# A change to a kernel

A Trainium2 kernel in raw Bass. Each change is traced through the code before it is run; then its result is given, and at the end why.

## The inputs

From the reference program:

~~~python
D_MODEL = 1024
BATCH = 1
SEQ = 512
DEPTH = 2
DEC_BATCH = 1
DEC_SEQ = 1024
PAST_LEN = 128
GRID_W = 64
BLOCK = 128
HEAD_DIM = 64
CONV_DIM = D_MODEL // 2
CONV_WIDTH = 31
WIN_HEADS = (D_MODEL // 2) // HEAD_DIM
WIN_KV_HEADS = 2
WINDOW = 128
ROT_DIM_B = HEAD_DIM // 4
ROPE_THETA_B = 500000.0
AX_HEADS = D_MODEL // HEAD_DIM
AX_KV_HEADS = 4
ROPE_THETA_C = 10000.0
N_EXPERTS = 16
D_EXPERT = D_MODEL
CAPACITY_FACTOR = 2
ALPHA = (2 * DEPTH) ** 0.25
BETA = (8 * DEPTH) ** -0.25
N_EVEN = (DEPTH + 1) // 2
N_ODD = DEPTH // 2
AB_Q = WIN_HEADS * HEAD_DIM
AB_KV = WIN_KV_HEADS * HEAD_DIM
AB_IN = 2 * CONV_DIM + AB_Q + 2 * AB_KV
C_Q = AX_HEADS * HEAD_DIM
C_KV = AX_KV_HEADS * HEAD_DIM
C_IN = C_Q + 2 * C_KV
LN_EPS = 1e-5
RMS_EPS = 1e-6
kernel_name = 'hybrid_conv_window_axial_ec_encoder'
_drawn_inputs = setup_inputs
def setup_inputs(seed: int = 0) -> dict:
    key = jax.random.key(seed)
    ks = jax.random.split(key, 24)
    nrm = jax.random.normal
    f32 = jnp.float32
    d = D_MODEL
    return {
        'x_prompt': nrm(ks[0], (BATCH, SEQ, d), f32),
        'x_sample': nrm(ks[1], (DEC_BATCH, DEC_SEQ, d), f32),
        'ab_w_in': nrm(ks[2], (N_EVEN, d, AB_IN), f32) * d ** -0.5,
        'ab_conv_w': nrm(ks[3], (N_EVEN, CONV_WIDTH, CONV_DIM), f32) * CONV_WIDTH ** -0.5,
        'ab_conv_b': nrm(ks[4], (N_EVEN, CONV_DIM), f32) * 0.02,
        'ab_conv_ln_g': 1.0 + 0.02 * nrm(ks[5], (N_EVEN, CONV_DIM), f32),
        'ab_conv_ln_b': 0.02 * nrm(ks[6], (N_EVEN, CONV_DIM), f32),
        'ab_sink': nrm(ks[7], (N_EVEN, WIN_HEADS), f32),
        'ab_w_out': nrm(ks[8], (N_EVEN, CONV_DIM + AB_Q, d), f32) * (CONV_DIM + AB_Q) ** -0.5 * BETA,
        'c_w_in': nrm(ks[9], (N_ODD, d, C_IN), f32) * d ** -0.5,
        'c_q_norm': 1.0 + 0.02 * nrm(ks[10], (N_ODD, HEAD_DIM), f32),
        'c_k_norm': 1.0 + 0.02 * nrm(ks[11], (N_ODD, HEAD_DIM), f32),
        'c_w_out': nrm(ks[12], (N_ODD, C_Q, d), f32) * C_Q ** -0.5 * BETA,
        'ln1_g': 1.0 + 0.02 * nrm(ks[13], (DEPTH, d), f32),
        'ln1_b': 0.02 * nrm(ks[14], (DEPTH, d), f32),
        'moe_router': nrm(ks[15], (DEPTH, d, N_EXPERTS), f32) * d ** -0.5,
        'moe_w_gate': nrm(ks[16], (DEPTH, N_EXPERTS, d, D_EXPERT), f32) * d ** -0.5,
        'moe_w_up': nrm(ks[17], (DEPTH, N_EXPERTS, d, D_EXPERT), f32) * d ** -0.5,
        'moe_w_down': nrm(ks[18], (DEPTH, N_EXPERTS, D_EXPERT, d), f32) * D_EXPERT ** -0.5 * BETA,
        'ln2_g': 1.0 + 0.02 * nrm(ks[19], (DEPTH, d), f32),
        'ln2_b': 0.02 * nrm(ks[20], (DEPTH, d), f32),
    }
def setup_inputs(seed=0):
    import zlib
    import numpy as np
    out = dict(_drawn_inputs(seed))
    spreads = {}
    factors = {'ab_conv_b': 8.0,
     'ab_conv_ln_g': 8.0,
     'ab_conv_ln_b': 8.0,
     'ab_sink': 45.566,
     'c_q_norm': 8.0,
     'c_k_norm': 8.0}
    for name, (base, spread) in spreads.items():
        noise = np.random.default_rng([zlib.crc32(name.encode()), seed]).standard_normal(out[name].shape)
        drawn = base * np.exp(spread * noise) if base else spread * noise
        out[name] = __import__('jax').numpy.asarray(drawn.astype(out[name].dtype))
    for name, factor in factors.items():
        out[name] = (out[name] * factor).astype(out[name].dtype)
    return out
~~~

## The kernel

This version passes the check below. Parts that the changes do not touch are left out, as marked.

~~~python
from contextlib import ExitStack, contextmanager
import numpy as np
import concourse.bass as bass
from concourse import mybir
P = 128
D = 1024
KD = D // P
SEQ = (512, 1024)
GROUP_TILES = tuple(s // P for s in SEQ)
GROUP_FIRST = (0, GROUP_TILES[0])
TILES = sum(GROUP_TILES)
TOK = TILES * P
HALF = 512
DEPTH = 2
DH = 64
CONV = 512
CT = CONV // P
TAPS = 31
WIN_H, WIN_KV = 8, 2
WIN_Q, WIN_KVD = WIN_H * DH, WIN_KV * DH
AB_IN = 2 * CONV + WIN_Q + 2 * WIN_KVD
ROT = DH // 4
AX_H, AX_KV = 16, 4
AX_Q, AX_KVD = AX_H * DH, AX_KV * DH
C_IN = AX_Q + 2 * AX_KVD
GRID_W = 64
EXPERTS = 16
CAP = tuple(2 * s // EXPERTS for s in SEQ)
SLOTS = sum(CAP)
ALPHA = (2 * DEPTH) ** 0.25
SCALE = DH ** -0.5
LN_EPS = 1e-5
RMS_EPS = 1e-6
MASKED = -1.0e30
PROMPT_ROW = 64
SEGMENT_ROW = 32
SEGMENT = tuple(n // 2 for n in SEQ)
STRIP = 32
PICK_ROWS = PROMPT_ROW + SEGMENT_ROW + EXPERTS
# ... lines 40 to 46 stand in the diff
ALU = mybir.AluOpType
ACT = mybir.ActivationFunctionType
AX = mybir.AxisListType
class Steps:
    def __init__(self, eng, sem):
        self.eng, self.sem, self.base, self.here = eng, sem, 0, 0
    def add(self, instruction):
        instruction.then_inc(self.sem, 1)
        self.here += 1
        return self.base + self.here
    def settle(self):
        self.eng.wait_ge(self.sem, self.base + self.here)
    def link(self, instruction):
        self.add(instruction)
        self.settle()
    @contextmanager
    def loop(self, turns, each):
        start = self.base + self.here
        with self.eng.Fori(0, turns) as i:
            self.base, self.here = start + i * each, 0
            yield i
            assert self.here == each, (self.here, each)
        self.base, self.here = start + turns * each, 0
class Tile:
    def __init__(self, i, n):
        self.t, self.pair, self.slot = i * 2 + n, i + n // 2, n % 2
        self.i, self.n = i, n
    def next(self, by=1):
        return Tile(self.i, self.n + by)
def tile_steps(loop, step):
    step(Tile(0, 0), True, True, False, False)
    step(Tile(0, 1), True, True, True, False)
    with loop as i:
        step(Tile(i, 2), True, True, True, True)
        step(Tile(i, 3), True, True, True, True)
    step(Tile(0, TILES - 2), True, True, True, True)
    step(Tile(0, TILES - 1), True, False, True, True)
    step(Tile(0, TILES), False, False, True, True)
    step(Tile(0, TILES + 1), False, False, False, True)
class Core:
    def __init__(self, nc):
        self.nc, self.count, self.stack, self.sems = nc, 0, None, None
    @contextmanager
    def stage(self):
        outer = self.stack, self.sems
        self.sems = []
        with ExitStack() as self.stack:
            yield
            if self.sems:
                self.nc.clear_and_free_semaphores(self.sems)
                self.nc.all_engine_barrier()
        self.stack, self.sems = outer
    def sb(self, name, shape, dt=F32):
        self.count += 1
        return self.stack.enter_context(self.nc.sbuf_tensor(f"{name}_{self.count}", shape, dt))
    def ps(self, name, cols):
        self.count += 1
        return self.stack.enter_context(self.nc.psum_tensor(f"{name}_{self.count}", [P, cols], F32))
    def sem(self, name):
        self.count += 1
        self.sems.append(self.nc.alloc_semaphore(f"{name}_{self.count}"))
        return self.sems[-1]
    def block(self):
        return self.nc.Block()
def next_address(nc):
    return -(-nc.sbuf_base // 32) * 32
def row_broadcast(vector, parts=P):
    return vector.rearrange("(o n) -> o n", o=1).to_broadcast([parts, vector.shape[0]])
def layer_norm_rows(nc, steps, row, out, stats, mv, gain, shift, var_ready, rstd_ready, tile):
    n = row.shape[1] // HALF
    for h in range(n):
        steps.add(nc.vector.bn_stats(stats[:, 6 * h:6 * h + 6], row[:, h * HALF:(h + 1) * HALF]))
    steps.settle()
    nc.vector.memset(mv[:, 2:3], 0.0)
    steps.link(nc.vector.bn_aggr(mv[:, 0:2], stats[:, 0:6 * n]))
    nc.vector.tensor_scalar(mv[:, 2:3], mv[:, 1:2], LN_EPS, None, ALU.add).then_inc(var_ready, 1)
    steps.eng.wait_ge(rstd_ready, tile + 1)
    steps.link(nc.vector.tensor_scalar(out, row, mv[:, 0:1], mv[:, 3:4], ALU.subtract, ALU.mult))
    if shift is None:
        return nc.vector.tensor_tensor(out, out, gain, ALU.mult)
# ... lines 127 to 130 left out
def tap_reach(part, step):
    g = 0 if part[0] < SEQ[0] else 1
    a, b = GROUP_FIRST[g] * P, (GROUP_FIRST[g] + GROUP_TILES[g]) * P
# ... lines 134 to 145 left out
def project_conv_window(c, m, glu, keys, values, cat, taps, conv_b, under_picks, under_cat):
# ... lines 147 to 151 left out
    with c.stage():
# ... lines 153 to 167 left out
        conv = cat[:, 0:CT, :]
        xT_ps, ug_ps, qkv_ps, q_ps, g_ps = c.ps("xT_ps", 1024), c.ps("ug_ps", 1024), c.ps("qkv_ps", 1024), c.ps("q_ps", WIN_Q), c.ps("g_ps", CONV)
        ident_in, taps_in, x_in = c.sem("ident_in"), c.sem("taps_in"), [c.sem("x_in0"), c.sem("x_in1")]
        qkv_in, ug_in = [c.sem(f"qkv_in{k}") for k in range(KD)], [c.sem(f"ug_in{k}") for k in range(KD)]
        qkv_high, qkv_low, ug_high, ug_low = (c.sem(n) for n in ("qkv_high", "qkv_low", "ug_high", "ug_low"))
        xT_done, xh_ready, xl_ready, qkv_done, copied, rotated, qkT_done, qT_ready, k_ready, q_stored = (
            c.sem(n) for n in ("xT_done", "xh_ready", "xl_ready", "qkv_done", "copied", "rotated", "qkT_done", "qT_ready", "k_ready", "q_stored"))
        ug_done, sig_ready, gl_ready, gT_done, glu_ready, dve, tapped, cleared = (
            c.sem(n) for n in ("ug_done", "sig_ready", "gl_ready", "gT_done", "glu_ready", "dve", "tapped", "cleared"))
# ... lines 177 to 180 left out
        with c.block() as block:
# ... lines 182 to 306 left out
            def _(v):
                s = Steps(v, dve)
                done = [0]
                def low_x(t):
                    v.wait_ge(xh_ready, t + 1)
                    nc.vector.tensor_tensor(xl[:, t % 2, :], xT_ps[:], xh[:, t % 2, :].bitcast(F32), ALU.subtract).then_inc(xl_ready, 1)
                def low_ug(k):
                    v.wait_ge(ug_high, k + 1)
                    nc.vector.tensor_tensor(wl[:, k, ug_cols], raw_ug[:, k % 6, :], wh[:, k, ug_cols].bitcast(F32), ALU.subtract).then_inc(ug_low, 1)
# ... lines 316 to 343 left out
                for k in range(KD):
                    v.wait_ge(qkv_high, k + 1)
                    nc.vector.tensor_tensor(wl[:, k, kv_cols], raw_qkv[:, k, :], wh[:, k, kv_cols].bitcast(F32), ALU.subtract).then_inc(qkv_low, 1)
# ... lines 347 to 363 left out
def window_and_taps(c, m, keys, values, glu, cat, taps, conv_b, early, left):
# ... lines 365 to 370 left out
    with c.stage():
# ... lines 372 to 380 left out
        conv = cat[:, 0:CT, :]
        loaded, q_in, weights_in = c.sem("loaded"), [c.sem(f"q_in{u}") for u in range(RING)], c.sem("weights_in")
        scores, masked, bias, expd, inverse, normed, pT_done, pT_act, o_done, oT_out, dve, tapped = (
            c.sem(n) for n in ("scores", "masked", "bias", "expd", "inverse", "normed", "pT_done", "pT_act", "o_done",
# ... lines 385 to 390 left out
        with c.block() as block:
# ... lines 392 to 499 left out
            def _(act):
# ... lines 501 to 517 left out
                def out(t):
                    act.wait_ge(o_done, 2 * t + 2)
                    nc.scalar.activation(cat[:, CT:2 * CT, t * P:(t + 1) * P], o_ps[:].rearrange("p (c n) -> p c n", c=CT), ACT.Copy).then_inc(oT_out, 1)
# ... lines 521 to 529 left out
def norm_channels(c, m, cat, early, wh, wl):
    nc = c.nc
    PAIRS, AHEAD = TILES // 2, 4
    with c.stage():
# ... lines 534 to 538 left out
        ident_in, par_in, const, dve = c.sem("ident_in"), c.sem("par_in"), c.sem("const"), c.sem("dve")
        turned, var_ready, rstd_ready, bias_ready, normed, returned, cat_ready = (
            c.sem(n) for n in ("turned", "var_ready", "rstd_ready", "bias_ready", "normed", "returned", "cat_ready"))
        w_high, w_low = c.sem("w_high"), c.sem("w_low")
        def as_raw(k, view):
            return view.rearrange("p (j n) -> p j n", n=early[k].shape[2])
        with c.block() as block:
# ... lines 546 to 551 left out
            def _(pool):
                pool.memset(half[:], -0.5).then_inc(const, 1)
                pool.wait_ge(const, 1)
                for t in range(TILES):
                    pool.wait_ge(var_ready, t + 1)
                    pool.tensor_tensor(mv[:, t % AHEAD, 3:4], mv[:, t % AHEAD, 2:3], half[:], ALU.pow).then_inc(rstd_ready, 1)
            @block.tensor
            def _(pe):
                def turn(t):
                    if t >= AHEAD:
                        pe.wait_ge(normed, t - AHEAD + 1)
                    for ct in range(CT):
                        last = nc.tensor.transpose(f_ps[t % AHEAD][:, ct * P:(ct + 1) * P], cat[:, ct, t * P:(t + 1) * P], ident[:])
# ... lines 565 to 582 left out
            def _(v):
                s = Steps(v, dve)
                def measure(t):
# ... lines 586 to 591 left out
                    nc.vector.tensor_scalar(of[:, 2:3], of[:, 1:2], LN_EPS, None, ALU.add).then_inc(var_ready, 1)
# ... lines 593 to 596 left out
                def low(k):
                    v.wait_ge(w_high, k + 1)
                    nc.vector.tensor_tensor(as_raw(k, wl[:, k, :]), early[k], as_raw(k, wh[:, k, :]).bitcast(F32), ALU.subtract).then_inc(w_low, 1)
                measure(0)
                measure(1)
                for t in range(TILES):
# ... lines 603 to 605 left out
                    if t >= TILES - KD:
                        low(t - (TILES - KD))
                v.wait_ge(w_low, KD)
            @block.scalar
            def _(act):
# ... lines 611 to 613 left out
                    if t >= 2:
                        act.wait_ge(returned, t - 1)
                    nc.scalar.activation(row[:, t % 2, :], f_ps[t % AHEAD][:], ACT.Identity, bias=of[:, 4:5], scale=of[:, 3:4]).then_inc(normed, 1)
                def silu(pair):
                    act.wait_ge(returned, 2 * pair + 2)
                    for ct in range(CT):
                        last = nc.scalar.activation(cat[:, ct, pair * 2 * P:(pair + 1) * 2 * P], b_ps[pair % 2][:, ct * 2 * P:(ct + 1) * 2 * P], ACT.Silu,
                                                    bias=par[:, 1, ct:ct + 1], scale=par[:, 0, ct:ct + 1])
                    last.then_inc(cat_ready, 1)
                def high(k):
                    nc.scalar.activation(as_raw(k, wh[:, k, :]), early[k], ACT.Copy).then_inc(w_high, 1)
                high(0)
                high(1)
                for t in range(TILES):
                    normalise(t)
                    if t < KD - 2:
                        high(t + 2)
                    if t == 0:
                        act.wait_ge(par_in, 32)
                    if t >= 3 and t % 2:
                        silu((t - 3) // 2)
                silu(PAIRS - 1)
                act.wait_ge(cat_ready, PAIRS)
def out_weight_rows(m, layer, k):
    w_out = m["ab_w_out"][0] if layer == 0 else m["c_w_out"][0]
    heads = [2 * k + side if layer == 0 and k < CT else k // 4 * 8 + side * 4 + k % 4 for side in range(2)]
    return [w_out[head * DH:(head + 1) * DH, :] for head in heads]
def early_weight(keys, k):
    return keys[:, 2 * k:2 * k + 2, 0:SEQ[0]]
class Picks:
    def __init__(self, c):
        self.left = c.sb("left", [PICK_ROWS, 2, SEGMENT[1]])
        self.best, self.where = c.sb("best", [PICK_ROWS, CAP[1]]), c.sb("where", [PICK_ROWS, CAP[1]], U32)
    def clear(self, nc, steps):
        steps.add(nc.vector.memset(self.best[:], 0.0))
        steps.add(nc.vector.memset(self.where[:], 0))
        steps.settle()
        return nc.vector.memset(self.left[:, 0, :], -1.0)
    def place(self, tile):
        g = 0 if tile < GROUP_FIRST[1] else 1
        part, at = divmod((tile - GROUP_FIRST[g]) * P, SEGMENT[g])
        row = (PROMPT_ROW if g == 0 else 0) + part * SEGMENT_ROW
        return self.left[row:row + EXPERTS, 0, at:at + P]
    def round(self, nc, steps, r):
        rows = slice(0, SAMPLE_ROWS if r < SAMPLE_ROUNDS else PICK_ROWS)
        now, eight = self.left[rows, r % 2, :], slice(8 * r, 8 * r + 8)
        steps.link(nc.vector.max(out=self.best[rows, eight], in_=now))
        steps.add(nc.vector.max_index(out=self.where[rows, eight], in_max=self.best[rows, eight], in_values=now))
        if r + 1 < ROUNDS:
            steps.link(nc.vector.match_replace(out=self.left[rows, (r + 1) % 2, :], in_to_replace=self.best[rows, eight], in_values=now, imm_value=-2.0))
        else:
            steps.settle()
def project_out(c, m, layer, early, x_src, cat, picks, spare, wh=None):
    nc = c.nc
    with c.stage():
        EARLY, SPLIT = len(early), wh is not None
        raw = c.sb("w_raw", [P, 2, D]) if EARLY < KD else None
        if not SPLIT:
            wh = c.sb("w_high", [P, KD, D], F32R)
        wl = spare[:, 0:KD * D].rearrange("p (k n) -> p k n", k=KD)
        wr, fold, four = c.sb("router", [P, KD, STRIP]), c.sb("fold", [P, EXPERTS]), c.sb("logits_in_four", [P, P])
        ident = c.sb("ident", [P, P])
        gain, shift = c.sb("gain", [P, D]), c.sb("shift", [P, D])
        ah, al = (spare[:, (KD + 2 * n) * D:(KD + 2 * n + 2) * D].rearrange("p (u k n) -> p u k n", u=2, k=KD) for n in range(2))
        x = c.sb("x", [P, 2, D])
        row = c.sb("row", [P, D])
        stats, mv = c.sb("stats", [P, 12]), c.sb("mv", [P, 4])
        half = c.sb("minus_half", [P, 1])
        x1, ax1 = c.sb("x1", [P, 2, D]), c.sb("ax1", [P, 2, D])
        xT = c.sb("xT", [P, D])
        late = [] if EARLY == KD else [raw[:, 0, :], raw[:, 1, :], x1[:, 0, :], x1[:, 1, :], ax1[:, 0, :], ax1[:, 1, :], row[:], xT[:]]
        def raw_weight(k):
            return early[k] if k < EARLY else late[k - EARLY]
        def as_raw(k, view):
            return view if k >= EARLY else view.rearrange("p (j n) -> p j n", n=early[k].shape[2])
        prob, pr = c.sb("prob", [P, EXPERTS]), c.sb("prob_stats", [P, 4])
        y_ps, t_ps = [c.ps("y_ps0", D), c.ps("y_ps1", D)], c.ps("t_ps", D)
        r_ps, rT_ps = c.ps("r_ps", HALF), c.ps("rT_ps", HALF)
        tables_in, w_in, a_in = c.sem("tables_in"), [c.sem(f"w_in{k}") for k in range(KD)], [c.sem("a_in0"), c.sem("a_in1")]
        w_high, w_low, a_high, a_low = c.sem("w_high"), c.sem("w_low"), c.sem("a_high"), c.sem("a_low")
        y_done, res_done, var_ready, rstd_ready, x1_ready, ax_ready, xT_done, xT_ready, r_done, neg_ready, exp_done, prob_ready, rT_done, aff_ready, dve, const = (
            c.sem(n) for n in ("y_done", "res_done", "var_ready", "rstd_ready", "x1_ready", "ax_ready", "xT_done", "xT_ready", "r_done",
                               "neg_ready", "exp_done", "prob_ready", "rT_done", "aff_ready", "dve", "const"))
        blank, four_done, four_ready = c.sem("blank"), c.sem("four_done"), c.sem("four_ready")
        TABLES = 16 * (4 + P // STRIP)
        four_ps, logits = r_ps[:, 0:P], r_ps[:, 2 * P:2 * P + EXPERTS]
        def row_of(t):
            return (t + GROUP_FIRST[1]) % TILES
        def tile_rows(t):
            return slice(row_of(t) * P, (row_of(t) + 1) * P)
        def steps_of(step):
            for t in range(TILES + 2):
                step(Tile(0, t), t < TILES, t + 1 < TILES, 1 <= t <= TILES, t >= 2)
        x1_out = [c.sem("x1_out0"), c.sem("x1_out1")]
        with c.block() as block:
            @block.sync
            def _(sp):
                def load(a):
                    sp.dma_start(x[:, a.slot, :], x_src[tile_rows(a.t), :]).then_inc(a_in[a.slot], 16)
                for k in range(EARLY, KD):
                    for side, rows in enumerate(out_weight_rows(m, layer, k)):
                        sp.dma_start(raw_weight(k)[DH * side:DH * (side + 1), :], rows).then_inc(w_in[k], 16)
                load(Tile(0, 0))
                sp.dma_start(ident[:], m["ident"]).then_inc(tables_in, 16)
                sp.dma_start(gain[:], row_broadcast(m["ln1_g"][layer])).then_inc(tables_in, 16)
                sp.dma_start(shift[:], row_broadcast(m["ln1_b"][layer])).then_inc(tables_in, 16)
                sp.dma_start(wr[:, :, 0:EXPERTS], m["moe_router"][layer].rearrange("(k p) n -> p k n", p=P)).then_inc(tables_in, 16)
                for strip in range(P // STRIP):
                    sp.dma_start(fold[strip * STRIP:(strip + 1) * STRIP, :], m["ident"][0:STRIP, 0:EXPERTS]).then_inc(tables_in, 16)
                load(Tile(0, 1))
                for t in range(2, TILES):
                    sp.wait_ge(res_done, t + 1)
                    load(Tile(0, t))
            @block.gpsimd
# ... lines 728 to 738 stand in the diff
                    if h == 0 and blocks[0] == 0:
                        pe.wait_ge(a_low, at.t + 1)
                        pe.wait_ge(res_done, at.t + 1)
                    cols = slice(h * HALF, (h + 1) * HALF)
                    for k in blocks:
                        if arriving:
                            pe.wait_ge(w_low, k + 1)
                        for n, (one, other) in enumerate(((ah, wh), (ah, wl), (al, wh))):
                            last = nc.tensor.matmul(y_ps[at.slot][:, cols], one[:, at.slot, k, :], other[:, k, cols],
                                                    start=(k == 0 and n == 0), stop=(k == KD - 1 and n == 2))
                    if h == 1 and blocks[-1] == KD - 1:
                        last.then_inc(y_done, 1)
                def step(at, product, following, normed, routed):
                    before, old = at.next(-1), at.next(-2)
                    arriving = not normed and not SPLIT
                    if product:
                        products(at, 0, arriving, range(0, KD // 2))
                    if routed:
                        if old.t == 0:
                            pe.wait_ge(blank, 1)
                        pe.wait_ge(xT_ready, old.t + 1)
                        pe.wait_ge(prob_ready, old.t + 1)
                        for k in range(KD):
                            strip = k % (P // STRIP)
                            last = nc.tensor.matmul(four_ps[strip * STRIP:(strip + 1) * STRIP, :], wr[:, k, :], xT[:, k * P:(k + 1) * P],
                                                    start=(k < P // STRIP), stop=(k >= KD - P // STRIP))
                        last.then_inc(four_done, 1)
                    if product:
                        products(at, 0, arriving, range(KD // 2, KD))
                    if routed:
                        pe.wait_ge(four_ready, old.t + 1)
                        nc.tensor.matmul(logits, four[:], fold[:], start=True, stop=True).then_inc(r_done, 1)
                    if product:
                        products(at, 1, False, range(0, KD // 2))
                    if normed:
                        pe.wait_ge(tables_in, TABLES)
                        pe.wait_ge(x1_ready, before.t + 1)
                        for k in range(KD):
                            last = nc.tensor.transpose(t_ps[:, k * P:(k + 1) * P], x1[:, before.slot, k * P:(k + 1) * P], ident[:])
                        last.then_inc(xT_done, 1)
                    if routed:
                        pe.wait_ge(prob_ready, old.t + 2)
                        pe.wait_ge(aff_ready, old.t + 1)
                        nc.tensor.transpose(rT_ps[0:EXPERTS, 0:P], prob[:], ident[:]).then_inc(rT_done, 1)
                    if product:
                        products(at, 1, False, range(KD // 2, KD))
                steps_of(step)
            @block.vector
            def _(v):
                s = Steps(v, dve)
                done = [0]
                def rounds(count):
                    if count:
                        v.wait_ge(aff_ready, GROUP_TILES[1] + 1)
                    for _ in range(count):
                        picks.round(nc, s, done[0])
                        done[0] += 1
                def low(a):
                    v.wait_ge(a_high, a.t + 1)
                    nc.vector.tensor_tensor(al[:, a.slot, :, :], cat[:, :, tile_rows(a.t)], ah[:, a.slot, :, :].bitcast(F32), ALU.subtract).then_inc(a_low, 1)
                def step(at, product, following, normed, routed):
                    new, old = at.next(-1), at.next(-2)
                    if normed:
                        v.wait_ge(y_done, new.t + 3)
                        v.wait_ge(a_in[new.slot], new.pair * 16 + 16)
                        if new.t > 0:
                            v.wait_ge(x1_ready, new.t)
                        nc.vector.scalar_tensor_tensor(row[:], x[:, new.slot, :], ALPHA, y_ps[new.slot][:], ALU.mult, ALU.add).then_inc(res_done, 1)
                        v.wait_ge(res_done, new.t + 3)
                        v.wait_ge(x1_out[new.slot], new.pair * 32 + 32)
                        v.wait_ge(xT_done, new.t + 1)
                        v.wait_ge(ax_ready, new.t + 1)
                        for h in range(2):
                            s.add(nc.vector.bn_stats(stats[:, 6 * h:6 * h + 6], row[:, h * HALF:(h + 1) * HALF]))
                        s.settle()
                        s.link(nc.vector.bn_aggr(mv[:, 0:2], stats[:]))
                        nc.vector.tensor_scalar(mv[:, 2:3], mv[:, 1:2], LN_EPS, None, ALU.add).then_inc(var_ready, 1)
# ... lines 816 to 823 stand in the diff
                        if at.t == TILES:
                            rounds(1)
# ... lines 826 to 832 stand in the diff
                    low(Tile(0, 0))
                else:
                    for k in range(KD):
                        v.wait_ge(w_high, k + 1)
                        if k and EARLY:
                            v.wait_ge(w_low, k)
                        nc.vector.tensor_tensor(as_raw(k, wl[:, k, :]), raw_weight(k), as_raw(k, wh[:, k, :]).bitcast(F32), ALU.subtract).then_inc(w_low, 1)
                        if k == 0:
                            low(Tile(0, 0))
                s.add(nc.vector.memset(wr[:, :, EXPERTS:STRIP], 0.0))
                picks.clear(nc, s).then_inc(blank, 1)
                v.wait_ge(tables_in, TABLES)
                steps_of(step)
                assert done[0] == SOON_ROUNDS
            @block.scalar
            def _(act):
                def high(a):
                    act.wait_ge(y_done, a.t + 1)
                    nc.scalar.activation(ah[:, a.slot, :, :], cat[:, :, tile_rows(a.t)], ACT.Copy).then_inc(a_high, 1)
                def step(at, product, following, normed, routed):
                    new, old = at.next(-1), at.next(-2)
                    if following:
                        high(at.next())
                    if routed:
                        act.wait_ge(four_done, old.t + 1)
                        nc.scalar.activation(four[:], four_ps, ACT.Copy).then_inc(four_ready, 1)
                    if normed:
                        act.wait_ge(x1_ready, new.t + 1)
                        act.wait_ge(x1_out[new.slot], new.pair * 32 + 32)
                        nc.scalar.activation(ax1[:, new.slot, :], x1[:, new.slot, :], ACT.Copy, scale=ALPHA).then_inc(ax_ready, 1)
                        act.dma_start(m["x1"][tile_rows(new.t), :], x1[:, new.slot, :]).then_inc(x1_out[new.slot], 16)
                        act.wait_ge(ax_ready, new.t + 3)
                        act.dma_start(m["acc"][tile_rows(new.t), :], ax1[:, new.slot, :]).then_inc(x1_out[new.slot], 16)
                    if routed:
                        act.wait_ge(neg_ready, old.t + 1)
                        act.wait_ge(rT_done, old.t + 1)
                        nc.scalar.activation(prob[:], logits, ACT.Exp, bias=pr[:, 0:1], accum_out=pr[:, 1:2]).then_inc(exp_done, 1)
                    if normed:
                        act.wait_ge(xT_done, new.t + 3)
                        nc.scalar.activation(xT[:], t_ps[:], ACT.Copy).then_inc(xT_ready, 1)
                    if routed:
                        act.wait_ge(rT_done, old.t + 2)
                        if old.t == 0:
                            act.wait_ge(blank, 1)
                        nc.scalar.activation(picks.place(row_of(old.t)), rT_ps[0:EXPERTS, 0:P], ACT.Copy).then_inc(aff_ready, 1)
                act.sem_inc(xT_done, 2)
                act.sem_inc(y_done, 2)
                act.sem_inc(ax_ready, 2)
                act.sem_inc(aff_ready, 1)
                act.sem_inc(rT_done, 1)
                for u in range(2):
                    act.sem_inc(x1_out[u], 32)
                if SPLIT:
                    high(Tile(0, 0))
                else:
                    for k in range(KD):
                        if k >= EARLY:
                            act.wait_ge(w_in[k], 32)
                        nc.scalar.activation(as_raw(k, wh[:, k, :]), raw_weight(k), ACT.Copy).then_inc(w_high, 1)
                        if k == 0:
                            high(Tile(0, 0))
                steps_of(step)
                for u in range(2):
                    act.wait_ge(x1_out[u], 32 * (TILES // 2) + 32)
def experts(c, m, layer, selected, soon=()):
    nc = c.nc
    R = PROMPT_ROW + EXPERTS
    N = SEGMENT[1]
    BEST = CAP[1]
    SC, PC = CAP[1], CAP[0]
    CHUNKS, PIECES = 6, 12
    RAW, SPLIT = 4, 4
    GU = KD
    QUADS = KD // 2
    TURN_AFTER = (3, 4, 5, 6)
    PAIRS = EXPERTS // 2
    BLANKS = 13
    with c.stage():
        raw = c.sb("raw", [P, RAW, 4 * D])
        ident = c.sb("ident", [P, P])
# ... lines 913 to 920 left out
        high, low = c.sb("high", [P, SPLIT, 2 * D], F32R), c.sb("low", [P, SPLIT, 2 * D], F32R)
# ... lines 922 to 932 left out
        loaded, zeroed, chosen, listed = (c.sem(n) for n in ("loaded", "zeroed", "chosen", "listed"))
        w_in = [c.sem(f"w_in{n}") for n in range(RAW)]
        x_in = [c.sem("x_in0"), c.sem("x_in1")]
        gids_ready, sids_ready, high_ready, low_ready, piece_done, turned, xh_ready, xT_ready = (
            c.sem(n) for n in ("gids_ready", "sids_ready", "high_ready", "low_ready", "piece_done", "turned", "xh_ready", "xT_ready"))
        cross_ready = c.sem("cross_ready")
        summed, silu_ready, h_made, hi_ready, h_ready, yl_ready, ys_ready, yp_ready, added, dve = (
            c.sem(n) for n in ("summed", "silu_ready", "h_made", "hi_ready", "h_ready", "yl_ready", "ys_ready", "yp_ready", "added", "dve"))
        turn_done, fetched, soon_in = c.sem("turn_done"), c.sem("fetched"), c.sem("soon_in")
# ... lines 942 to 947 left out
        def piece_view(n):
            slot = raw[:, n // 2 % RAW, :]
            if n % PIECES < GU:
                at = n % 2 * P
                return slot.rearrange("p (n k f) -> p n k f", n=2, k=KD)[:, :, :, at:at + P]
            return slot.rearrange("p (n k f) -> p n k f", n=2, k=2)[:, n % 2, :, :]
        def split_view(part, n):
            slot = part[:, n % SPLIT, :]
            if n % PIECES < GU:
                return slot.rearrange("p (n k f) -> p n k f", n=2, k=KD)
            return slot.rearrange("p (k f) -> p k f", k=2)
# ... lines 959 to 964 left out
        def pairs_of(eng, pair):
            with eng.Fori(0, PAIRS - 1) as i:
                pair(i, False)
            pair(PAIRS - 1, True)
        with c.block() as block:
            @block.sync
            def _(sp):
# ... lines 972 to 974 left out
                with sp.Fori(0, PAIRS) as i:
# ... lines 976 to 1045 left out
            def _(pe):
# ... lines 1047 to 1063 left out
                def pair(i, at_last):
                    for u in range(2):
                        e = i * 2 + u
                        pe.wait_ge(xT_ready, e * QUADS + QUADS)
                        for f in range(GU):
                            pe.wait_ge(low_ready, e * PIECES + f + 1 + 2 * RAW)
                            pe.wait_ge(summed, e * KD + f + 1)
                            wh, wl = split_view(high, f), split_view(low, f)
# ... lines 1072 to 1087 left out
                        for n in range(GU, PIECES):
                            pe.wait_ge(low_ready, e * PIECES + n + 1 + 2 * RAW)
                            wh, wl = split_view(high, n), split_view(low, n)
# ... lines 1091 to 1164 left out
            def _(v):
# ... lines 1166 to 1172 left out
                def split(e, u, n):
                    v.wait_ge(high_ready, e * PIECES + n + 1)
                    at = u * PIECES + n
                    nc.vector.tensor_tensor(split_view(low, at), piece_view(at), split_view(high, at).bitcast(F32), ALU.subtract).then_inc(low_ready, 1)
                def turn(u, first, q, at_first=False):
                    v.wait_ge(xh_ready, first + q + 1)
                    nc.vector.tensor_tensor(xT[:, u, 2 * q:2 * q + 2, 1, :], turned_view(q, at_first),
                                            xT[:, u, 2 * q:2 * q + 2, 0, :].bitcast(F32), ALU.subtract).then_inc(xT_ready, 1)
                def rest_of_h(e, n):
                    v.wait_ge(hi_ready, e * KD + n + 1)
                    hf = h[:, n % 2, :]
                    nc.vector.tensor_tensor(hT[:, n, SLOTS:SLOTS + PC], hf[:, SC:SLOTS], hT[:, n, SC:SLOTS].bitcast(F32), ALU.subtract)
                    nc.vector.tensor_tensor(hT[:, n, SLOTS + PC:2 * SLOTS], hf[:, 0:SC], hT[:, n, 0:SC].bitcast(F32), ALU.subtract).then_inc(h_ready, 1)
# ... lines 1186 to 1188 left out
                for r in range(SOON_ROUNDS, ROUNDS):
# ... lines 1190 to 1198 left out
                s.add(nc.vector.tensor_tensor(wheref[0:R, :], wheref[0:R, :], otherf, ALU.subtract))
# ... lines 1200 to 1244 left out
def project_axial(c, m, keys, values, under_keys, under_picks, soon):
# ... lines 1246 to 1252 left out
    with c.stage():
# ... lines 1254 to 1275 left out
        tables_in, norms_in, ident_in = c.sem("tables_in"), c.sem("norms_in"), c.sem("ident_in")
        w_in, r_in, rope_in = [c.sem(f"w_in{k}") for k in range(KD)], [c.sem("r_in0"), c.sem("r_in1")], [c.sem("rope_in0"), c.sem("rope_in1")]
        x2_out, q_out = c.sem("x2_out"), c.sem("q_out")
        w_high, w_low = c.sem("w_high"), c.sem("w_low")
        const, dve, var_ready, rstd_ready, x2_ready, xT_done, xh_ready, xl_ready, chunk_done, copied, squared, ms_ready, rms_ready = (
            c.sem(n) for n in ("const", "dve", "var_ready", "rstd_ready", "x2_ready", "xT_done", "xh_ready", "xl_ready", "chunk_done",
                               "copied", "squared", "ms_ready", "rms_ready"))
        rotated, high_ready, parts_ready, qkT_done, qT_ready = (
            c.sem(n) for n in ("rotated", "high_ready", "parts_ready", "qkT_done", "qT_ready"))
# ... lines 1285 to 1288 left out
        with c.block() as block:
# ... lines 1290 to 1327 left out
            def _(pool):
                pool.memset(half[:], -0.5).then_inc(const, 1)
                pool.wait_ge(const, 1)
                def layer_norm_root(t):
                    pool.wait_ge(var_ready, t + 1)
# ... lines 1333 to 1456 left out
            def _(v):
                s = Steps(v, dve)
                def stats_of(t):
# ... lines 1460 to 1465 left out
                    nc.vector.tensor_scalar(mean[:, 2:3], mean[:, 1:2], LN_EPS, None, ALU.add).then_inc(var_ready, 1)
                def apply(t):
                    row, mean = r[:, t % 2, :], mv[:, t % 2, :]
                    s.link(nc.vector.scalar_tensor_tensor(row, row, mean[:, 0:1], gain[:], ALU.subtract, ALU.mult))
                    v.wait_ge(rstd_ready, t + 1)
                    nc.vector.scalar_tensor_tensor(row, row, mean[:, 3:4], shift[:], ALU.mult, ALU.add).then_inc(x2_ready, 1)
                def low_x(t):
                    v.wait_ge(xh_ready, t + 1)
                    nc.vector.tensor_tensor(xl[:, t % 2, :], xT_ps[:], xh[:, t % 2, :].bitcast(F32), ALU.subtract).then_inc(xl_ready, 1)
# ... lines 1475 to 1497 left out
                def low(t):
                    v.wait_ge(high_ready, t + 1)
                    nc.vector.tensor_tensor(by_head[:, :, 1, :], heads(t), by_head[:, :, 0, :].bitcast(F32), ALU.subtract).then_inc(parts_ready, 1)
                def low_w(k):
                    v.wait_ge(w_high, k + 1)
                    nc.vector.tensor_tensor(wl[:, k, :], raw[k][:], wh[:, k, :].bitcast(F32), ALU.subtract).then_inc(w_low, 1)
# ... lines 1504 to 1521 left out
                for t in range(TILES + 1):
# ... lines 1523 to 1532 left out
                    if t:
                        low(t - 1)
def axial_attention(c, m, keys, values, cat, early):
# ... lines 1536 to 1540 left out
    with c.stage():
# ... lines 1542 to 1547 left out
        loaded, q_in = c.sem("loaded"), [c.sem("q_in0"), c.sem("q_in1")]
        weights_in = c.sem("weights_in")
        low_up, low_down, keys_ready, spread_in = c.sem("low_up"), c.sem("low_down"), c.sem("keys_ready"), c.sem("spread_in")
# ... lines 1551 to 1553 left out
        scores, top_ready, expd, inverse, p_ready, pT_done, pT_ready, pv_done, o_out = (
            c.sem(n) for n in ("scores", "top_ready", "expd", "inverse", "p_ready", "pT_done", "pT_ready", "pv_done", "o_out"))
        def schedule(eng, g, run):
            first, tiles = GROUP_FIRST[g], GROUP_TILES[g]
            run(first, 0, 0, False)
            run(first, 1, 1, False)
            with eng.Fori(0, tiles - 2) as i:
# ... lines 1561 to 1568 left out
        with c.block() as block:
            @block.sync
            def _(sp):
# ... lines 1572 to 1579 left out
                with sp.Fori(1, GROUP_TILES[0]) as t:
# ... lines 1581 to 1583 left out
                with sp.Fori(GROUP_TILES[0], GROUP_TILES[0] + 2) as t:
                    load(t)
                sp.wait_ge(scores, number(GROUP_TILES[0], 0, 2 * SET))
# ... lines 1587 to 1589 left out
                with sp.Fori(GROUP_TILES[0] + 2, TILES) as t:
# ... lines 1591 to 1593 left out
            def _(pe):
# ... lines 1595 to 1598 left out
                for g in range(len(SEQ)):
# ... lines 1600 to 1641 left out
                    pe.wait_ge(pT_ready, number(first + GROUP_TILES[g], 0, 1))
                    for k in range(nk // P):
                        pv(first + GROUP_TILES[g] - 1, 1, k)
# ... lines 1645 to 1679 left out
            def _(act):
# ... lines 1681 to 1685 left out
                for g in range(len(SEQ)):
# ... lines 1687 to 1695 left out
                    def out(tile, side):
                        act.wait_ge(pv_done, tile * 2 + side + 3)
                        nc.scalar.activation(cat[:, SHARE * side:SHARE * (side + 1), bass.ds(tile * P, P)],
# ... lines 1699 to 1706 left out
                    for side in range(2):
                        out(first + GROUP_TILES[g] - 1, side)
def final_norm(c, m):
    nc = c.nc
    with c.stage():
# ... lines 1712 to 1715 left out
        r_in = [c.sem(f"r_in{t}") for t in range(TILES)]
        affine_in, const, total_ready, mean_ready, squares_ready, var_ready, rstd_ready, centred, y_ready, y_out = (
            c.sem(n) for n in ("affine_in", "const", "total_ready", "mean_ready", "squares_ready", "var_ready", "rstd_ready",
                               "centred", "y_ready", "y_out"))
        with c.block() as block:
# ... lines 1721 to 1743 left out
            def _(pool):
                pool.memset(half[:], -0.5).then_inc(const, 1)
                pool.wait_ge(const, 1)
                for t in range(TILES):
                    one = slice(t, t + 1)
                    pool.wait_ge(var_ready, t + 1)
                    pool.tensor_tensor(rstd[:, one], var[:, one], half[:], ALU.pow).then_inc(rstd_ready, 1)
            @block.vector
            def _(v):
                def variance(t):
                    one = slice(t, t + 1)
                    v.wait_ge(squares_ready, t + 1)
                    nc.vector.tensor_scalar(var[:, one], squares[:, one], 1.0 / D, LN_EPS, ALU.mult, ALU.add).then_inc(var_ready, 1)
# ... lines 1757 to 1769 left out
def trunk(nc, m):
# ... lines 1771 to 1775 left out
    with c.stage():
        under_picks = next_address(nc)
        picks = Picks(c)
        with c.stage():
            under_cat = next_address(nc)
            cat = c.sb("cat", [P, KD, TOK])
            with c.stage():
# ... lines 1783 to 1785 left out
                left = project_conv_window(c, m, glu, keys, values, cat, taps, conv_b, under_picks, under_cat)
# ... lines 1787 to 1789 left out
                window_and_taps(c, m, keys, values, glu, cat, taps, conv_b, early, left)
            spare, wh = c.sb("spare", [P, (KD + 4) * D], F32R), c.sb("w_high", [P, KD, D], F32R)
            wl = spare[:, 0:KD * D].rearrange("p (k n) -> p k n", k=KD)
            norm_channels(c, m, cat, early, wh, wl)
            project_out(c, m, 0, early, m["x"], cat, picks, spare[:], wh)
# ... lines 1795 to 1799 left out
        with c.stage():
# ... lines 1801 to 1804 left out
            cat = c.sb("cat", [P, KD, TOK])
            early = [early_weight(under_keys, k) for k in range(3)]
            axial_attention(c, m, keys, values, cat, early)
            project_out(c, m, 1, early, m["x2"], cat, picks, keys[:].rearrange("p k n -> p (k n)"))
# ... lines 1809 to 1848 left out
~~~

## The check

Each version is built for the chip and then run in the instruction-level simulator with its race detector on. The run must end, and the outputs must be finite and agree with the reference within bounds. A version can fail by a data race, a semaphore race, a deadlock, NaN or inf, wrong values, a read of memory that it has not written, or a refusal by the build. The simulator fills memory that was never written with NaN and refuses most reads of bytes that still belong to an earlier tile. The race detector takes semaphore waits and drains, with what follows from them, as order. Queue order serves between TensorE's matmuls and transposes, except in the row-tile case below; on another engine it does not order a compute instruction's write after an earlier compute instruction's read, whatever the distance. It also counts as data races, when nothing orders them, two engines on one PSUM bank and 32-partition quadrant, reads included; two matmuls from different row tiles of one tiling mode into one bank and quadrant; and two Pool instructions in which different Q7 cores both read or both write the same 16 partitions, the cores being counted from each operand's start partition. A wait on an engine's compute instruction covers its earlier compute instructions. Most reads of SBUF or PSUM bytes last written under another tensor's name are refused, padding included.

## Change 1, to the kernel above

~~~diff
--- before.py
+++ after.py
@@ -40,7 +40,7 @@
 SAMPLE_ROWS = SEGMENT_ROW + EXPERTS
 ROUNDS = CAP[1] // 8
 SAMPLE_ROUNDS = ROUNDS - CAP[0] // 8
-SOON_ROUNDS = SAMPLE_ROUNDS - 1
+SOON_ROUNDS = SAMPLE_ROUNDS
 F32 = mybir.dt.float32
 F32R = mybir.dt.float32r
 U32 = mybir.dt.uint32
@@ -728,11 +728,14 @@
             def _(pool):
                 pool.memset(half[:], -0.5).then_inc(const, 1)
                 pool.wait_ge(const, 1)
-                with pool.Fori(0, TILES // 2) as i:
-                    for u in range(2):
-                        t = i * 2 + u
-                        pool.wait_ge(var_ready, t + 1)
+                for t in range(TILES + 1):
+                    if t:
+                        pool.wait_ge(var_ready, t)
                         pool.tensor_tensor(mv[:, 3:4], mv[:, 2:3], half[:], ALU.pow).then_inc(rstd_ready, 1)
+                    if t + 1 < TILES:
+                        a = Tile(0, t + 1)
+                        pool.wait_ge(a_high, a.t + 1)
+                        pool.tensor_tensor(al[:, a.slot, :, :], cat[:, :, tile_rows(a.t)], ah[:, a.slot, :, :].bitcast(F32), ALU.subtract).then_inc(a_low, 1)
             @block.tensor
             def _(pe):
                 def products(at, h, arriving, blocks=range(KD)):
@@ -816,8 +819,6 @@
                         s.link(nc.vector.scalar_tensor_tensor(row[:], row[:], mv[:, 0:1], gain[:], ALU.subtract, ALU.mult))
                         v.wait_ge(rstd_ready, new.t + 1)
                         nc.vector.scalar_tensor_tensor(x1[:, new.slot, :], row[:], mv[:, 3:4], shift[:], ALU.mult, ALU.add).then_inc(x1_ready, 1)
-                    if following:
-                        low(at.next())
                     if routed:
                         v.wait_ge(r_done, old.t + 1)
                         nc.vector.tensor_reduce(pr[:, 0:1], logits, AX.X, ALU.max, negate=True).then_inc(neg_ready, 1)
@@ -826,7 +827,7 @@
                         v.wait_ge(exp_done, old.t + 1)
                         s.link(nc.vector.reciprocal(pr[:, 2:3], pr[:, 1:2]))
                         nc.vector.tensor_scalar(prob[:], prob[:], pr[:, 2:3], None, ALU.mult).then_inc(prob_ready, 1)
-                    rounds({GROUP_TILES[1] + 1: 1, GROUP_TILES[1] + 2: 2, GROUP_TILES[1] + 3: 2, TILES: 1}.get(at.t, 0))
+                    rounds({GROUP_TILES[1] + 1: 1, GROUP_TILES[1] + 2: 3, GROUP_TILES[1] + 3: 2, TILES: 1}.get(at.t, 0))
                 v.sem_inc(res_done, 2)
                 v.sem_inc(prob_ready, 1)
                 if SPLIT:
~~~

### Trace

1. The hunks in order.
   - `SOON_ROUNDS` goes from `SAMPLE_ROUNDS - 1` to `SAMPLE_ROUNDS`. It touches the assert in `project_out` and the range start in `experts`.
   - The Pool body changes from a `Fori` of 12 pow instructions to an unrolled loop over `t` in 0..12. It now also does the subtraction into `al[:, a.slot]` for tiles 1 to 11. It touches `var_ready`, `rstd_ready`, `a_high`, `a_low`, `cat`, `ah`, `al`.
   - The Vector step loses `if following: low(at.next())`, with its wait on `a_high` and its increment of `a_low`.
   - The `rounds` table has 3 instead of 2 at step `GROUP_TILES[1] + 2`.

2. Rounds count. `CAP` is (64, 128), so `ROUNDS` is 16 and `SAMPLE_ROUNDS` is 16 - 8 = 8. `SOON_ROUNDS` is now 8. The table gives 1 at step 9, 3 at step 10, 2 at step 11 and 1 at step 12. The separate `if at.t == TILES: rounds(1)` adds one, so the total is 8 and `assert done[0] == SOON_ROUNDS` holds.

3. Does the extra round touch rows still being filled? Round 7 satisfies `r < SAMPLE_ROUNDS`, so it uses rows 0 to 47. It reads `left[rows, 1]` and writes `left[rows, 0]`. Prompt tiles are placed in slot 0 from row 64 up (`PROMPT_ROW + part * SEGMENT_ROW`), so the rows are disjoint. Round 8, the first over all 112 rows, reads slot 0. That slot holds the prompt rows, the sample rows left by round 7, and the memset -1.0 elsewhere. The rounds start after `v.wait_ge(aff_ready, GROUP_TILES[1] + 1)`, which is 9: one preload and eight tiles. This closes for `project_out`. The body of the round loop in `experts` is left out.

4. Legality of the Pool subtraction. All three operands are SBUF: `al` and `ah` are views of `spare`, and `cat` is SBUF. Per the Trainium skill's GPSIMD reference, the prohibition concerns PSUM, and elementwise work is only slower on that engine. Each operand starts at partition 0, spans 128 partitions and has shape [128, 8, 128]. Core k keeps to its own 16 partitions. `cat` was written in an earlier stage that ended in an all-engine barrier. `ah` is written by `high(a)` before `a_high`. No fault appears here.

5. Pool loop by hand.
   - t = 0: no pow. Then `a = Tile(0, 1)`, slot 1, wait `a_high >= 2`, write `al[:, 1]`, `a_low` + 1.
   - t = 1: wait `var_ready >= 1`, pow, then tile 2, slot 0, wait `a_high >= 3`.
   - t = 6: wait `var_ready >= 6`, pow, then tile 7, slot 1, wait `a_high >= 8`.
   - t = 11: wait `var_ready >= 11`, pow. `t + 1 < TILES` is false.
   - t = 12: wait `var_ready >= 12`, pow.
   The loop gives 12 pow instructions and 11 subtractions. With `low(Tile(0, 0))` on Vector, `a_low` ends at 12, which is the largest value the tensor engine awaits.

6. Can the Pool order block the pipeline? The tensor engine at step 2 needs `a_low >= 3`. That needs Pool at t = 1, hence `var_ready >= 1`. Vector gives that in step 1 after `y_done >= 3`, which means product 0 is complete. It also waits on `xT_done >= 1`, `ax_ready >= 1` and `x1_out >= 32`, all met by preloads. Product 0 and that part of Vector step 1 need nothing from product 2. For a middle step, tile 7 needs `var_ready >= 6`, i.e. product 5. Product 5 is two before 7, so no cycle forms.

7. Reuse of the `al` slots. Pool writes slot 0 for tile 2 after `a_high >= 3`. `high(Tile 2)` waits `y_done >= 3`, i.e. preload 2 plus product 0. The reads by product 0 are therefore over, and the same pattern covers tile 3 after product 1. The WAR side closes through `act.wait_ge(y_done, a.t + 1)`.

8. Pow and `mv`. Pool writes `mv[:, 3:4]` for tile t after `var_ready >= t + 1`. Vector reads it for `x1` under `x1_ready`, and in the next step waits `x1_ready >= new.t` before continuing to the next `var_ready`. The Pool subtractions between pow instructions touch neither `mv` nor `half`. This closes.

9. Who increments `a_low` now? Tile 0 is still done by Vector: `low(Tile(0, 0))` ends in `.then_inc(a_low, 1)`. Tile 1 is done by Pool with `.then_inc(a_low, 1)`. The tensor engine's first wait is `pe.wait_ge(a_low, at.t + 1)`, i.e. `a_low >= 1`. Can Pool's increment for tile 1 meet it before Vector's for tile 0? The question is whether anything orders Pool's after Vector's.

10. Pool's first subtraction waits only for `const` (its own memset) and `a_high >= 2`. The second `a_high` comes from `high(Tile(0, 1))` in Scalar step 0, behind `act.wait_ge(y_done, 2)`. Scalar's own `act.sem_inc(y_done, 2)` satisfies that. Before it, Scalar runs `high(Tile(0, 0))` and, in layer 1, the weight highs behind `w_in`. None of these waits on a Vector result. So Pool's tile 1 chain never passes through Vector.

11. Vector's tile 0 work waits `a_high >= 1` and, in layer 1, follows the first weight subtraction. It waits for nothing from Pool. The two increments of `a_low` are concurrent in both layers. The next wait at the product, `pe.wait_ge(res_done, 1)`, is met by `v.sem_inc(res_done, 2)`, which is issued before `low(Tile(0, 0))` and says nothing about its completion.

12. Consequence. `a_low` reads 1 after either increment. If Pool's comes first, the tensor engine reads `al[:, 0]` while Vector may still be writing it. On the likely timing in layer 0, Vector starts one `a_high` earlier and runs the faster elementwise path, so its increment probably arrives first and the values come out right. That timing is not an order, and the wait for 1 remains ambiguous. Before the change every `a_low` came from Vector, so count 1 could mean only tile 0.

13. Later counts. `a_low >= 2` needs both early increments, since Pool's tile 2 increment requires product 0, which follows the first wait. From there each count is reached in order. The ambiguity is confined to the first wait in each `project_out`.

14. Weighing. The rounds, Pool legality, slot reuse and absence of a cycle all close. What remains is the wait `a_low >= 1`, which an unordered Vector or Pool increment can meet. It exists on every schedule and is already present in layer 0. The unordered read of `al[:, 0]` is its consequence and would show as a data race only if Pool's increment came first. The forecast is a refusal as a semaphore race on `a_low`, with a data race on `al` slot 0 as the second possibility.

Verdict before the run: it fails with a semaphore race (chance of passing: 4 in 100).

### Result

The version failed with a semaphore race.

~~~text
SemaphoreRace: PE (I-4998) waits for semaphore $114 a_low_154 >= 1, which can be met by DVE (I-5903) (incremented it to 1) and also by Pool (I-4950) (incremented it to 2): on hardware the wait may pass after either.
~~~

## Why change 1 failed

Another version passed the same check. Against the failing version:

~~~diff
--- before.py
+++ after.py
@@ -694,6 +694,7 @@
         y_done, res_done, var_ready, rstd_ready, x1_ready, ax_ready, xT_done, xT_ready, r_done, neg_ready, exp_done, prob_ready, rT_done, aff_ready, dve, const = (
             c.sem(n) for n in ("y_done", "res_done", "var_ready", "rstd_ready", "x1_ready", "ax_ready", "xT_done", "xT_ready", "r_done",
                                "neg_ready", "exp_done", "prob_ready", "rT_done", "aff_ready", "dve", "const"))
+        a_low_next = c.sem("a_low_next")
         blank, four_done, four_ready = c.sem("blank"), c.sem("four_done"), c.sem("four_ready")
         TABLES = 16 * (4 + P // STRIP)
         four_ps, logits = r_ps[:, 0:P], r_ps[:, 2 * P:2 * P + EXPERTS]
@@ -735,12 +736,15 @@
                     if t + 1 < TILES:
                         a = Tile(0, t + 1)
                         pool.wait_ge(a_high, a.t + 1)
-                        pool.tensor_tensor(al[:, a.slot, :, :], cat[:, :, tile_rows(a.t)], ah[:, a.slot, :, :].bitcast(F32), ALU.subtract).then_inc(a_low, 1)
+                        pool.tensor_tensor(al[:, a.slot, :, :], cat[:, :, tile_rows(a.t)], ah[:, a.slot, :, :].bitcast(F32), ALU.subtract).then_inc(a_low_next, 1)
             @block.tensor
             def _(pe):
                 def products(at, h, arriving, blocks=range(KD)):
                     if h == 0 and blocks[0] == 0:
-                        pe.wait_ge(a_low, at.t + 1)
+                        if at.t == 0:
+                            pe.wait_ge(a_low, 1)
+                        else:
+                            pe.wait_ge(a_low_next, at.t)
                         pe.wait_ge(res_done, at.t + 1)
                     cols = slice(h * HALF, (h + 1) * HALF)
                     for k in blocks:
~~~

The change splits the producers of `a_low`. Tile 0 still comes from Vector, through `low(Tile(0, 0))`, while tiles 1 to 11 come from Pool's `.then_inc(a_low, 1)`.

Pool's first subtraction waits only for `const` and `a_high >= 2`. The second `a_high` follows `act.wait_ge(y_done, 2)`, which `act.sem_inc(y_done, 2)` meets, so nothing in that chain passes through Vector. The tensor engine's first `pe.wait_ge(a_low, at.t + 1)` asks for 1, and either increment can supply it. In the run DVE made it 1 and Pool made it 2. The pair is named by the message; that it belongs to layer 0 is likely.

The deciding rule is the message's: a wait must not be met by either of two increments that nothing orders.

The repair gives Pool its own `a_low_next`. `pe.wait_ge(a_low, 1)` can then mean only tile 0, and `pe.wait_ge(a_low_next, at.t)` counts Pool's increments 1 to 11. This cures the fault.

A chip could be harmed. The Trainium skill's architecture page says engines run independently and that unsynchronised access to the same memory is a real hazard. Were Pool first, the matmuls could read `al[:, 0]` before Vector finished it. Timing makes Vector likely first; the bad order is not run.

The trace in hindsight. Steps 9 to 11 decided it: a Pool chain free of any Vector result, against a wait for 1. The message's DVE 1, Pool 2 matches the order that step 12 called probable.

Step 13's conclusion holds, but its reason, "requires product 0, which follows the first wait", is too thin, since product 0 could pass on Pool's increment alone. What closes it is `pool.wait_ge(var_ready, t)` with t = 1, because Vector issues that `var_ready` after `low(Tile(0, 0))`.

Step 14's possible data race on `al` slot 0 is absent from the passing version, whose first wait only Vector can meet. Its pass also supports the closures on the eight rounds, Pool legality and the lack of a cycle. No step that decides rests on left-out lines.

To carry over. When part of a producer's work moves to another engine but keeps its semaphore, check for each wait on that semaphore whether every increment that the wait does not count is ordered after the wait or after the increments that it counts; the prologue item left behind is the one to trace.
